# A change to a kernel

A Trainium2 kernel in Tile for eight cores. Each change is traced through the code before it is run; then its result is given, and at the end why.

## The inputs

From the reference program:

~~~python
D_MODEL = 1024
BATCH = 1
SEQ = 2048
DEPTH = 1
N_META = 16
BLOCK = 128
PAD = BLOCK - N_META
HEAD_DIM = 64
SB_HEADS = 8
SB_WIDTH = SB_HEADS * HEAD_DIM
SWA_Q_HEADS = 16
SWA_KV_HEADS = 2
SWA_GROUP = SWA_Q_HEADS // SWA_KV_HEADS
SWA_WIDTH = SWA_Q_HEADS * HEAD_DIM
SWA_KV_WIDTH = SWA_KV_HEADS * HEAD_DIM
WINDOW = 128
ROPE_THETA = 10000.0
RMS_EPS = 1e-6
SPLITS = (SB_WIDTH, SB_WIDTH, SB_WIDTH, SWA_WIDTH, SWA_KV_WIDTH, SWA_KV_WIDTH, SB_WIDTH, SWA_WIDTH, D_MODEL, D_MODEL)
IN_COLS = sum(SPLITS)
kernel_name = "hybrid_stickbreak_swa_sink_gated"
_drawn_inputs = setup_float32
def setup_float32(seed: int = 0) -> dict:
    key = jax.random.key(0)
    ks = jax.random.split(key, 10)
    f32 = jnp.float32
    x = jax.random.normal(ks[0], (BATCH, SEQ, D_MODEL), f32)
    meta_tokens = jax.random.normal(ks[1], (N_META, D_MODEL), f32)
    norm_gain = 1.0 + 0.02 * jax.random.normal(ks[2], (DEPTH, D_MODEL), f32)
    w_in = jax.random.normal(ks[3], (DEPTH, D_MODEL, IN_COLS), f32) * D_MODEL ** -0.5
    w_branch_sb = jax.random.normal(ks[4], (DEPTH, SB_WIDTH, D_MODEL), f32) * SB_WIDTH ** -0.5
    w_branch_swa = jax.random.normal(ks[5], (DEPTH, SWA_WIDTH, D_MODEL), f32) * SWA_WIDTH ** -0.5
    w_out = jax.random.normal(ks[6], (DEPTH, D_MODEL, D_MODEL), f32) * D_MODEL ** -0.5
    attn_sinks = jax.random.normal(ks[7], (DEPTH, SWA_Q_HEADS), f32)
    final_norm_gain = 1.0 + 0.02 * jax.random.normal(ks[8], (D_MODEL,), f32)
    return {"x": x, "meta_tokens": meta_tokens, "norm_gain": norm_gain, "w_in": w_in,
            "w_branch_sb": w_branch_sb, "w_branch_swa": w_branch_swa, "w_out": w_out,
            "attn_sinks": attn_sinks, "final_norm_gain": final_norm_gain}
def setup_float32(seed=0):
    import zlib
    import numpy as np
    out = dict(_drawn_inputs(seed))
    spreads = {}
    factors = {'meta_tokens': 4.942, 'norm_gain': 8.0, 'attn_sinks': 8.0, 'final_norm_gain': 3.0}
    for name, (base, spread) in spreads.items():
        noise = np.random.default_rng([zlib.crc32(name.encode()), seed]).standard_normal(out[name].shape)
        drawn = base * np.exp(spread * noise) if base else spread * noise
        out[name] = __import__('jax').numpy.asarray(drawn.astype(out[name].dtype))
    for name, factor in factors.items():
        out[name] = (out[name] * factor).astype(out[name].dtype)
    return out
def setup_inputs():
    return {k: jnp.asarray(v).astype(jnp.bfloat16) for k, v in setup_float32(0).items()}
~~~

## The kernel

This version passes the check below. Lines that stand in the diff are not repeated here, as marked.

~~~python
import numpy as np
import concourse.bass as bass
import concourse.tile as tile
from concourse import mybir
DT = mybir.dt
ALU = mybir.AluOpType
ACT = mybir.ActivationFunctionType
F32, BF16, F16 = DT.float32, DT.bfloat16, DT.float16
GROUPS = [list(range(8))]
NB = 16
T = 2176
PAD = 112
NEG = -1.0e30
O_SBQ, O_SBK, O_SBV, O_SWQ, O_SWK, O_SWV, O_SBZ, O_SWZ, O_GSB, O_GSW = (
    0, 512, 1024, 1536, 2560, 2688, 2816, 3328, 4352, 5376)
def input_shard_spec():
    return {"attn_sinks": (None, ("core_a", "core_b", "hbm"))}
def _tables():
    half = 32
# ... lines 20 to 31 stand in the diff
    perm[swap, k] = 1.0
    ident = np.eye(128, dtype=np.float16)
    i = np.arange(128)[:, None]
    j = np.arange(256)[None, :]
# ... lines 36 to 59 stand in the diff
    with es:
        cst = es.enter_context(tc.tile_pool(name="cst", bufs=1))
        big = es.enter_context(tc.tile_pool(name="big", bufs=1))
        wk = es.enter_context(tc.tile_pool(name="wk", bufs=2))
        sm = es.enter_context(tc.tile_pool(name="sm", bufs=4))
        fw = es.enter_context(tc.tile_pool(name="fw", bufs=1))
        ps_t = es.enter_context(tc.tile_pool(name="ps_t", bufs=2, space=bass.MemoryType.PSUM))
        ps_p = es.enter_context(tc.tile_pool(name="ps_p", bufs=2, space=bass.MemoryType.PSUM))
# ... lines 68 to 200 stand in the diff
                phase["prev"], phase["cur"], phase["kind"] = phase["cur"], [], kind
            for p in phase["prev"]:
                tc.add_manual_dep(inst.ins, p.ins.name, mybir.DependencyInfo(mybir.DependencyClass.NoSync, mybir.DependencyReason.DATA), reason="act table")
            phase["cur"].append(inst)
        def swa(b0):
            mx = sm.tile([128, 4, 2], F32, name="mx")
            nmx = sm.tile([128, 4, 2], F32, name="nmx")
            den = sm.tile([128, 4, 2], F32, name="den")
            sk = sm.tile([128, 4, 2], F32, name="sk")
            rd = sm.tile([128, 4, 2], F32, name="rd")
            po4 = ps_o.tile([128, 4, 128], F32, name="po")
# ... lines 212 to 219 stand in the diff
                    nc.vector.tensor_tensor_reduce(smk[:, h, :], sc[:, 256 * h:256 * h + 256], mask[:], 0.125,
                                                   sinkf[:, h:h + 1], ALU.add, ALU.max, mx[:, i, h:h + 1])
                nc.vector.tensor_scalar(nmx[:, i, :], mx[:, i, :], -1.0, None, ALU.mult)
                pe = wk.tile([128, 2, 256], BF16, name="pe")
                for h in range(2):
                    act_phase("exp", nc.scalar.activation(pe[:, h, :], smk[:, h, :], ACT.Exp, bias=nmx[:, i, h:h + 1],
                                                          accum_out=den[:, i, h:h + 1]))
                pt = ps_t.tile([128, 8, 128], BF16, name="pt")
                for q in range(4):
                    nc.tensor.transpose(pt[:, q, :], pe[:, q // 2, 128 * (q % 2):128 * (q % 2) + 128], identb[:])
                pT = wk.tile([128, 4, 128], BF16, name="pT")
# ... lines 231 to 237 stand in the diff
            nc.vector.tensor_tensor(den[:], den[:], sk[:], ALU.add)
            nc.vector.tensor_scalar(den[:], den[:], 2.0, None, ALU.mult)
            nc.vector.reciprocal(rd[:], den[:])
            for i in range(4):
                for h in range(2):
# ... lines 243 to 267 stand in the diff
                n = min(8, nk - c)
                pt = ps_t.tile([128, 8, 128], BF16, name="pt")
                for q in range(n):
# ... lines 271 to 398 stand in the diff
~~~

## The check

Each version is built for the chip and then run in the instruction-level simulator with its race detector on. The run must end, and the outputs must be finite and agree with the reference within bounds. A version can fail by a data race, a semaphore race, a deadlock, NaN or inf, wrong values, a read of memory that it has not written, or a refusal by the build. The simulator fills memory that was never written with NaN and refuses most reads of bytes that still belong to an earlier tile. Tile gives a tile its slot at its first write; tiles of one tag take their slots in the order in which the code first writes them, while other ready work may be reordered; a deadlock over slots is found when the kernel is built.

## Change 1, to the kernel above

~~~diff
--- before.py
+++ after.py
@@ -20,12 +20,12 @@
     inv = 10000.0 ** (-np.arange(half, dtype=np.float64) / half)
     pos = np.arange(T, dtype=np.float64) - PAD
     ang = inv[:, None] * pos[None, :]
-    cos = np.cos(ang)
-    sin = np.sin(ang)
-    c = np.concatenate([cos, cos], 0)
-    s = np.concatenate([-sin, sin], 0)
-    cos_t = np.concatenate([c, c], 0).astype(np.float16)
-    sin_t = np.concatenate([s, s], 0).astype(np.float16)
+    c = np.concatenate([np.cos(ang), np.cos(ang)], 0)
+    s = np.concatenate([-np.sin(ang), np.sin(ang)], 0)
+    c2 = np.concatenate([c, c], 0)
+    s2 = np.concatenate([s, s], 0)
+    cs_t = np.stack([c2[:, 128:], s2[:, 128:]], 1).astype(np.float16)
+    cs_r = np.stack([c2.T, s2.T], 1).astype(np.float16)
     k = np.arange(128)
     swap = (k // 64) * 64 + (k % 64 + 32) % 64
     perm = np.zeros((128, 128), np.float16)
@@ -36,24 +36,30 @@
     ok = (128 + i - j >= 0) & (128 + i - j < 128)
     m_sw = np.where(ok, 0.0, NEG).astype(np.float32)
     m_sw0 = np.where(ok & (j >= PAD), 0.0, NEG).astype(np.float32)
-    return cos_t, sin_t, perm, ident, m_sw, m_sw0
+    return cs_t, cs_r, perm, ident, m_sw, m_sw0
 def kernel(tc, ins, outs):
+    import ml_dtypes
     nc = tc.nc
     out = outs[0]
     x = ins["x"]
     w_in = ins["w_in"]
-    cos_np, sin_np, perm_np, ident_np, m_sw_np, m_sw0_np = _tables()
-    import ml_dtypes
+    cst_np, csr_np, perm_np, ident_np, m_sw_np, m_sw0_np = _tables()
     j = np.arange(128)
     m_sb_np = np.where(j[None, :] >= j[:, None], NEG, 0.0).astype(ml_dtypes.bfloat16)
-    d_cos = nc.inline_tensor(cos_np, name="c_cos")
-    d_sin = nc.inline_tensor(sin_np, name="c_sin")
+    d_cst = nc.inline_tensor(cst_np, name="c_cst")
+    d_csr = nc.inline_tensor(csr_np, name="c_csr")
     d_perm = nc.inline_tensor(perm_np, name="c_perm")
     d_id = nc.inline_tensor(ident_np, name="c_id")
     d_idb = nc.inline_tensor(ident_np.astype(ml_dtypes.bfloat16), name="c_idb")
     d_msw = nc.inline_tensor(m_sw_np, name="c_msw")
     d_msw0 = nc.inline_tensor(m_sw0_np, name="c_msw0")
     d_msb = nc.inline_tensor(m_sb_np, name="c_msb")
+    groups = [(4, 4), (8, 4), (12, 4), (0, 4)]
+    qs = sorted({8 // nb for _, nb in groups})
+    d_eq = {}
+    for q in qs:
+        R = 128 // q
+        d_eq[q] = nc.inline_tensor((j[:, None] % R == j[None, :] % R).astype(np.float32), name=f"c_eq{q}")
     pid = nc.sync.partition_id()
     from contextlib import ExitStack
     es = ExitStack()
@@ -68,133 +74,194 @@
         ps_z = es.enter_context(tc.tile_pool(name="ps_z", bufs=2, space=bass.MemoryType.PSUM))
         ps_o = es.enter_context(tc.tile_pool(name="ps_o", bufs=2, space=bass.MemoryType.PSUM))
         ecm = ExitStack()
-        xp = ecm.enter_context(tc.tile_pool(name="xp", bufs=2))
         ea = ecm.enter_context(tc.tile_pool(name="ea", bufs=1))
-        ew1 = ecm.enter_context(tc.tile_pool(name="ew1", bufs=1))
-        xsp = ecm.enter_context(tc.tile_pool(name="xsp", bufs=4))
         ew = ecm.enter_context(tc.tile_pool(name="ew", bufs=2))
+        xrow = x[0].rearrange("(b r p) d -> p b r d", b=2, r=8)
+        xs = [ea.tile([128, 1024], BF16, name=f"xs{i}") for i in range(3)]
+        nc.sync.dma_start(out=xs[1][:], in_=xrow[:, 0, bass.ds(pid, 1), :])
+        nc.sync.dma_start(out=xs[2][:], in_=xrow[:, 1, bass.ds(pid, 1), :])
         ident = cst.tile([128, 128], F16, name="ident")
-        identb = cst.tile([128, 128], BF16, name="identb")
+        nc.gpsimd.dma_start(out=ident[:], in_=d_id[:, :])
+        mhalf = cst.tile([128, 1], F32, name="mhalf")
+        nc.gpsimd.memset(mhalf[:], -0.5)
+        nc.vector.memset(xs[0][:], 0.0)
+        nc.gpsimd.dma_start(out=xs[0][PAD:128, :], in_=ins["meta_tokens"][:, :])
+        gk = cst.tile([128, 8], BF16, name="gk")
+        gkf = cst.tile([128, 8], F32, name="gkf")
+        nc.gpsimd.dma_start(out=gk[:], in_=ins["norm_gain"].rearrange("o (k p) -> p (o k)", p=128))
+        wv = w_in[0].rearrange("(k p) c -> p k c", p=128)
+        wqkv = wv[:, :, 0:1536].rearrange("p k (s c) -> p k s c", s=3)
+        wst = ea.tile([128, 8, 512], BF16, name="wst")
+        wkst = ea.tile([128, 8, 256], BF16, name="wkst")
+        nc.gpsimd.dma_start(out=wkst[:], in_=wv[:, :, O_SWK:O_SWK + 256])
+        nc.sync.dma_start(out=wst[:, :, 0:64], in_=wqkv[:, :, 0, bass.ds(pid * 64, 64)])
+        nc.sync.dma_start(out=wst[:, :, 64:128], in_=wqkv[:, :, 1, bass.ds(pid * 64, 64)])
+        nc.sync.dma_start(out=wst[:, :, 128:256], in_=wv[:, :, bass.ds(pid * 128 + O_SWQ, 128)])
+        csr = ea.tile([128, 3, 2, 128], F16, name="csr")
+        nc.sync.dma_start(out=csr[:, 1:3, :, :], in_=d_csr[128:, :, :].rearrange(
+            "(b r p) s c -> p b r (s c)", b=2, r=8)[:, :, bass.ds(pid, 1), :])
+        nc.gpsimd.dma_start(out=csr[:, 0, :, :], in_=d_csr[0:128, :, :])
+        nc.sync.dma_start(out=wst[:, :, 256:320], in_=wqkv[:, :, 2, bass.ds(pid * 64, 64)])
+        nc.sync.dma_start(out=wst[:, :, 320:384], in_=wv[:, :, bass.ds(pid * 64 + O_SBZ, 64)])
+        nc.sync.dma_start(out=wst[:, :, 384:512], in_=wv[:, :, bass.ds(pid * 128 + O_SWZ, 128)])
         perm = cst.tile([128, 128], F16, name="perm")
-        cosT = ea.tile([128, T], F16, name="cosT")
-        sinT = ea.tile([128, T], F16, name="sinT")
+        nc.gpsimd.dma_start(out=perm[:], in_=d_perm[:, :])
+        cs = ea.tile([128, 2, 2048], F16, name="cs")
+        nc.gpsimd.dma_start(out=cs[:], in_=d_cst[:, :, :])
         msw = cst.tile([128, 256], F32, name="msw")
         msw0 = cst.tile([128, 256], F32, name="msw0")
         msb = cst.tile([128, 128], BF16, name="msb")
+        identb = cst.tile([128, 128], BF16, name="identb")
         sink = cst.tile([128, 2], BF16, name="sink")
         sinkf = cst.tile([128, 2], F32, name="sinkf")
-        gk = cst.tile([128, 8], BF16, name="gk")
-        gkf = cst.tile([128, 8], F32, name="gkf")
-        gbc = ea.tile([128, 1024], BF16, name="gbc")
-        fgbc = cst.tile([128, 1024], BF16, name="fgbc")
-        mhalf = cst.tile([128, 1], F32, name="mhalf")
-        xs = {}
-        x0 = xsp.tile([128, 1024], BF16, name="xs")
-        nc.vector.memset(x0[:], 0.0)
-        nc.sync.dma_start(out=x0[PAD:128, :], in_=ins["meta_tokens"][:, :])
-        xs[0] = x0
-        nc.sync.dma_start(out=ident[:], in_=d_id[:, :])
-        nc.gpsimd.memset(mhalf[:], -0.5)
-        wv = w_in[0].rearrange("(k p) c -> p k c", p=128)
-        wqkv = wv[:, :, 0:1536].rearrange("p k (s c) -> p k s c", s=3)
-        wsw = wv[:, :, O_SWK:O_SWK + 256].rearrange("p k (s c) -> p k s c", s=2)
-        wst = ew1.tile([128, 8, 640], BF16, name="wst")
-        nc.gpsimd.dma_start(out=gk[:], in_=ins["norm_gain"].rearrange("o (k p) -> p (o k)", p=128))
-        for s_, dst in ((0, 0), (1, 64), (2, 320)):
-            nc.sync.dma_start(out=wst[:, :, dst:dst + 64], in_=wqkv[:, :, s_, bass.ds(pid * 64, 64)])
-        nc.sync.dma_start(out=wst[:, :, 256:320], in_=wsw[:, :, 0, bass.ds((pid // 4) * 64, 64)])
-        nc.sync.dma_start(out=wst[:, :, 384:448], in_=wsw[:, :, 1, bass.ds((pid // 4) * 64, 64)])
-        nc.sync.dma_start(out=wst[:, :, 128:256], in_=wv[:, :, bass.ds(pid * 128 + O_SWQ, 128)])
-        nc.sync.dma_start(out=wst[:, :, 448:512], in_=wv[:, :, bass.ds(pid * 64 + O_SBZ, 64)])
-        nc.sync.dma_start(out=wst[:, :, 512:640], in_=wv[:, :, bass.ds(pid * 128 + O_SWZ, 128)])
-        nc.vector.tensor_copy(gkf[:], gk[:])
-        W = ea.tile([128, 8, 704], F16, name="W")
-        for k in range(8):
-            nc.vector.tensor_scalar(W[:, k, 0:320], wst[:, k, 0:320], gkf[:, k:k + 1], None, ALU.mult)
-            nc.vector.tensor_scalar(W[:, k, 320:384], wst[:, k, 256:320], gkf[:, k:k + 1], None, ALU.mult)
-            nc.vector.tensor_scalar(W[:, k, 384:704], wst[:, k, 320:640], gkf[:, k:k + 1], None, ALU.mult)
-        nc.gpsimd.dma_start(out=perm[:], in_=d_perm[:, :])
-        nc.gpsimd.dma_start(out=cosT[:], in_=d_cos[:, :])
-        nc.gpsimd.dma_start(out=sinT[:], in_=d_sin[:, :])
         nc.gpsimd.dma_start(out=msw0[:], in_=d_msw0[:, :])
         nc.gpsimd.dma_start(out=sink[:], in_=ins["attn_sinks"][0, :].partition_broadcast(128))
         nc.gpsimd.dma_start(out=msw[:], in_=d_msw[:, :])
         nc.gpsimd.dma_start(out=identb[:], in_=d_idb[:, :])
         nc.gpsimd.dma_start(out=msb[:], in_=d_msb[:, :])
-        nc.vector.tensor_copy(sinkf[:], sink[:])
-        nc.gpsimd.dma_start(out=gbc[:], in_=ins["norm_gain"][0, :].partition_broadcast(128))
-        nc.gpsimd.dma_start(out=fgbc[:], in_=ins["final_norm_gain"][:].partition_broadcast(128))
-        QT = big.tile([128, T], F16, name="QT")
+        eq, gbq, fgq = {}, {}, {}
+        for q in qs:
+            N, R = 1024 // q, 128 // q
+            eq[q] = cst.tile([128, 128], F32, name=f"eq{q}")
+            gbq[q] = cst.tile([128, N], BF16, name=f"gbq{q}")
+            fgq[q] = cst.tile([128, N], BF16, name=f"fgq{q}")
+            nc.gpsimd.dma_start(out=eq[q][:], in_=d_eq[q][:, :])
+            for jq in range(q):
+                rs_ = slice(jq * R, jq * R + R)
+                nc.gpsimd.dma_start(out=gbq[q][rs_, :], in_=ins["norm_gain"][0, jq * N:jq * N + N].partition_broadcast(R))
+                nc.gpsimd.dma_start(out=fgq[q][rs_, :], in_=ins["final_norm_gain"][jq * N:jq * N + N].partition_broadcast(R))
+        QT = big.tile([128, 2048], F16, name="QT")
         KT = big.tile([128, T], F16, name="KT")
-        SQ = big.tile([128, T], F16, name="SQ")
-        KZ = big.tile([128, 2, T], F16, name="KZ")
-        V = big.tile([128, 17, 128], F16, name="V")
+        SQ = big.tile([128, 2, 2048], F16, name="SQ")
+        V = big.tile([128, 17, 64], F16, name="V")
         SZ = big.tile([128, NB, 192], F16, name="SZ")
         OG = big.tile([128, NB, 192], BF16, name="OG")
-        nc.gpsimd.memset(QT[64:128, :], 0.0)
-        nc.gpsimd.memset(KT[64:128, :], 0.0)
-        nc.gpsimd.memset(KZ[64:128, 0, :], 0.0)
-        nc.gpsimd.memset(KZ[0:64, 1, :], 0.0)
-        def rms(xt, junk):
-            ss = sm.tile([128, 1], F32, name="ss")
-            nc.scalar.activation(junk, xt, ACT.Square, accum_out=ss[:])
+        KVL = big.tile([128, 8, 2, 192], F16, name="KVL")
+        KV0 = big.tile([128, 192], F16, name="KV0")
+        Ps = [big.tile([128, T + 8], F32, name=f"P{i}") for i in range(2)]
+        ws = [big.tile([128, T], BF16, name=f"w{i}") for i in range(2)]
+        nc.vector.memset(KT[64:128, :], 0.0)
+        nc.vector.memset(QT[64:128, :], 0.0)
+        def rms_tail(ss_ap):
             ms = sm.tile([128, 1], F32, name="ms")
-            nc.vector.tensor_scalar(ms[:], ss[:], 1.0 / 1024, 1e-6, ALU.mult, ALU.add)
+            nc.vector.tensor_scalar(ms[:], ss_ap, 1.0 / 1024, 1e-6, ALU.mult, ALU.add)
             rs = sm.tile([128, 1], F32, name="rs")
             nc.gpsimd.tensor_tensor(rs[:], ms[:], mhalf[:], ALU.pow)
             return rs
-        def prep(kb, dst):
-            if kb:
-                xt = xsp.tile([128, 1024], BF16, name="xs")
-                nc.sync.dma_start(out=xt[:], in_=x[0, 128 * (kb - 1):128 * kb, :])
-            else:
-                xt = xs[0]
-            xn = xp.tile([128, 1024], F16, name="xn")
-            rs = rms(xt[:], xn[:])
-            nc.vector.tensor_scalar(xn[:], xt[:], rs[:], None, ALU.mult)
+        xT = [ea.tile([128, 8, 128], F16, name=f"xT{i}") for i in range(3)]
+        xg = [ea.tile([128, 8, 1024], F16, name=f"xg{g}") for g in range(2)]
+        def prep(i):
+            xn = ew.tile([128, 1024], F16, name="xn")
+            ss = sm.tile([128, 1], F32, name="ss")
+            nc.scalar.activation(xn[:], xs[i][:], ACT.Square, accum_out=ss[:])
+            rs = rms_tail(ss[:])
+            nc.vector.tensor_scalar(xn[:], xs[i][:], rs[:], None, ALU.mult)
             pt = ps_t.tile([128, 8, 128], F16, name="pt")
             for k in range(8):
                 nc.tensor.transpose(pt[:, k, :], xn[:, 128 * k:128 * (k + 1)], ident[:])
-            if kb % 2:
-                nc.vector.tensor_copy(dst, pt[:])
-            else:
-                nc.scalar.copy(dst, pt[:])
-        def proj_t(xc, c0, n):
-            cs = slice(c0, c0 + n)
+            nc.scalar.copy(xT[i][:, 0:4, :], pt[:, 0:4, :])
+            nc.vector.tensor_copy(xT[i][:, 4:8, :], pt[:, 4:8, :])
+        def bcast(dst, src, **kw):
+            with tc.collective(replica_groups=GROUPS, shared_outs=[dst], sems=1) as cc:
+                (recv,) = cc.sems
+                inc = cc.remote_dma_broadcast_einops(dst, src, remote_sem=recv, **kw)
+                cc.wait_inc(recv, inc, acquire=[dst])
+        for g in range(2):
+            prep(1 + g)
+            bcast(xg[g][:], xT[1 + g][:].rearrange("p k t -> p (k t)"), repeat="R p c -> S p R c")
+        prep(0)
+        nc.gpsimd.memset(SQ[64:128, 0, :], 0.0)
+        nc.gpsimd.memset(SQ[0:64, 1, :], 0.0)
+        for i in range(2):
+            nc.gpsimd.memset(Ps[i][:, T:T + 1], 1.0)
+            nc.gpsimd.memset(ws[i][:, 0:PAD], 0.0)
+        nc.vector.tensor_copy(gkf[:], gk[:])
+        nc.vector.tensor_copy(sinkf[:], sink[:])
+        Wkv = ea.tile([128, 8, 256], F16, name="Wkv")
+        W = ea.tile([128, 8, 512], F16, name="W")
+        for k in range(8):
+            nc.vector.tensor_scalar(Wkv[:, k, :], wkst[:, k, :], gkf[:, k:k + 1], None, ALU.mult)
+        for lo, hi in ((0, 256), (256, 512)):
+            for k in range(8):
+                nc.vector.tensor_scalar(W[:, k, lo:hi], wst[:, k, lo:hi], gkf[:, k:k + 1], None, ALU.mult)
+        KVS = ea.tile([128, 8, 2, 192], F16, name="KVS")
+        KB = ea.tile([128, 2, 192], F16, name="KB")
+        for i in (1, 2, 0):
+            pk = ps_p.tile([128, 512], F32, name="pp")
+            for k in range(8):
+                nc.tensor.matmul(pk[:, :256], xT[i][:, k, :], Wkv[:, k, :], start=k == 0, stop=k == 7)
+            raw = ew.tile([128, 256], F16, name="rawk")
+            nc.scalar.copy(raw[:], pk[:, :256])
+            t1 = ew.tile([128, 128], F16, name="t1k")
+            t2 = ew.tile([128, 128], F16, name="t2k")
+            nc.vector.tensor_tensor(t1[:], raw[:, 0:128], csr[:, i, 0, :], ALU.mult)
+            rsw = raw[:, 0:128].rearrange("p (g h c) -> p g h c", g=2, h=2)[:, :, ::-1, :]
+            nc.vector.tensor_tensor(t2[:].rearrange("p (g h c) -> p g h c", g=2, h=2), rsw,
+                                    csr[:, i, 1, :].rearrange("p (g h c) -> p g h c", g=2, h=2), ALU.mult)
+            kr = ew.tile([128, 2, 2, 64], F16, name="kr")
+            for d in range(2):
+                nc.vector.tensor_tensor(kr[:, :, d, :], t1[:].rearrange("p (g c) -> p g c", g=2),
+                                        t2[:].rearrange("p (g c) -> p g c", g=2), ALU.add)
+            pt = ps_t.tile([128, 8, 128], F16, name="pt")
+            for g in range(2):
+                nc.tensor.transpose(pt[:, g, :], kr[:, g, :, :].rearrange("p d c -> p (d c)"), ident[:])
+            for g in range(2):
+                rv = raw[:, 128 + 64 * g:192 + 64 * g]
+                if i:
+                    nc.scalar.copy(KVS[:, 4 * g:4 * g + 4, i - 1, 0:128], pt[:, g:g + 1, :].to_broadcast([128, 4, 128]))
+                    nc.vector.tensor_copy(KVS[:, 4 * g:4 * g + 4, i - 1, 128:192], rv.unsqueeze(1).to_broadcast([128, 4, 64]))
+                else:
+                    nc.scalar.copy(KB[:, g, 0:128], pt[:, g, :])
+                    nc.vector.tensor_copy(KB[:, g, 128:192], rv)
+        nc.sync.dma_start(out=KV0[:], in_=KB[:, bass.ds(pid // 4, 1), :])
+        bcast(KVL[:].rearrange("p r b c -> p r (b c)"), KVS[:].rearrange("p r b c -> p r (b c)"),
+              rearrange="R p S c -> S p R c")
+        def kv(kb):
+            if kb == 0:
+                return KV0
+            return KVL[:, (kb - 1) % 8, (kb - 1) // 8, :]
+        def proj_t(g, c):
+            c0 = 1024 * g + 512 * c
+            rhs = lambda k: xg[g][:, 4 * c:4 * c + 4, 128 * k:128 * k + 128]
+            sl = slice(c0, c0 + 512)
             pa = ps_p.tile([128, 512], F32, name="pp")
             for k in range(8):
-                nc.tensor.matmul(pa[:, :n], W[:, k, 0:128], xc[:, k, :], start=k == 0, stop=k == 7)
-            nc.scalar.copy(QT[0:64, cs], pa[0:64, :n])
-            nc.vector.tensor_copy(KT[0:64, cs], pa[64:128, :n])
-            for which in range(2):
-                pb = ps_p.tile([128, 512], F32, name="pp")
-                o = 128 + 128 * which
+                nc.tensor.matmul(pa[:], W[:, k, 0:128], rhs(k), start=k == 0, stop=k == 7)
+            nc.scalar.copy(QT[0:64, sl], pa[0:64, :])
+            nc.vector.tensor_copy(KT[0:64, 128 + c0:640 + c0], pa[64:128, :])
+            pb = ps_p.tile([128, 512], F32, name="pp")
+            for k in range(8):
+                nc.tensor.matmul(pb[:], W[:, k, 128:256], rhs(k), start=k == 0, stop=k == 7)
+            raw = ew.tile([128, 512], F16, name="raw")
+            nc.scalar.copy(raw[:], pb[:])
+            pr = ps_p.tile([128, 512], F32, name="pp")
+            nc.tensor.matmul(pr[:], perm[:], raw[:], start=True, stop=True)
+            t1 = ew.tile([128, 512], F16, name="t1")
+            nc.vector.tensor_tensor(t1[:], raw[:], cs[:, 0, sl], ALU.mult)
+            t2 = ew.tile([128, 512], F16, name="t2")
+            nc.vector.tensor_tensor(t2[:], pr[:], cs[:, 1, sl], ALU.mult)
+            nc.vector.tensor_tensor(SQ[0:64, 0, sl], t1[0:64, :], t2[0:64, :], ALU.add)
+            nc.vector.tensor_tensor(SQ[64:128, 1, sl], t1[64:128, :], t2[64:128, :], ALU.add)
+        def proj_r(g, r):
+            b = 8 * g + r
+            pa = ps_p.tile([128, 2, 256], F32, name="pp")
+            for i in range(2):
                 for k in range(8):
-                    nc.tensor.matmul(pb[:, :n], W[:, k, o:o + 128], xc[:, k, :], start=k == 0, stop=k == 7)
-                raw = ew.tile([128, 512], F16, name="raw")
-                nc.scalar.copy(raw[:, :n], pb[:, :n])
-                pr = ps_p.tile([128, 512], F32, name="pp")
-                nc.tensor.matmul(pr[:, :n], perm[:], raw[:, :n], start=True, stop=True)
-                t1 = ew.tile([128, 512], F16, name="t1")
-                nc.vector.tensor_tensor(t1[:, :n], raw[:, :n], cosT[:, cs], ALU.mult)
-                t2 = ew.tile([128, 512], F16, name="t2")
-                nc.vector.tensor_tensor(t2[:, :n], pr[:, :n], sinT[:, cs], ALU.mult)
-                if which == 0:
-                    nc.vector.tensor_tensor(SQ[:, cs], t1[:, :n], t2[:, :n], ALU.add)
-                else:
-                    nc.vector.tensor_tensor(KZ[0:64, 0, cs], t1[0:64, :n], t2[0:64, :n], ALU.add)
-                    nc.vector.tensor_tensor(KZ[64:128, 1, cs], t1[64:128, :n], t2[64:128, :n], ALU.add)
-        def proj_r(xc, j, kb):
-            n = 320 if kb else 128
+                    nc.tensor.matmul(pa[:, i, :], xg[g][:, r + i, 128 * k:128 * k + 128], W[:, k, 256:512],
+                                     start=k == 0, stop=k == 7)
+            nc.vector.tensor_copy(V[:, b + 1:b + 3, :], pa[:, :, 0:64])
+            sg = ew.tile([128, 2, 192], F32, name="sg")
+            nc.scalar.activation(sg[:], pa[:, :, 64:256], ACT.Tanh, scale=0.5)
+            nc.vector.scalar_tensor_tensor(SZ[:, b:b + 2, :], sg[:], 1.0, pa[:, :, 64:256], ALU.add, ALU.mult)
+        def proj_meta():
             pa = ps_p.tile([128, 512], F32, name="pp")
             for k in range(8):
-                nc.tensor.matmul(pa[:, :n], xc[:, k, 128 * j:128 * (j + 1)], W[:, k, 384:384 + n],
-                                 start=k == 0, stop=k == 7)
-            nc.vector.tensor_copy(V[:, kb, :], pa[:, 0:128])
-            if kb:
-                sg = ew.tile([128, 192], F32, name="sg")
-                nc.scalar.activation(sg[:], pa[:, 128:320], ACT.Tanh, scale=0.5)
-                nc.vector.scalar_tensor_tensor(SZ[:, kb - 1, :], sg[:], 1.0, pa[:, 128:320], ALU.add, ALU.mult)
+                nc.tensor.matmul(pa[:, :128], W[:, k, 0:128], xT[0][:, k, :], start=k == 0, stop=k == 7)
+            nc.vector.tensor_copy(KT[0:64, 0:128], pa[64:128, :128])
+            pa = ps_p.tile([128, 512], F32, name="pp")
+            for k in range(8):
+                nc.tensor.matmul(pa[:, :64], xT[0][:, k, :], W[:, k, 256:320], start=k == 0, stop=k == 7)
+            nc.vector.tensor_copy(V[:, 0, :], pa[:, :64])
         phase = {"prev": [], "cur": [], "kind": None}
         def act_phase(kind, inst):
             if phase["kind"] != kind:
@@ -212,8 +279,15 @@
             for i in range(4):
                 b = b0 + i
                 sc = ps_z.tile([128, 512], F32, name="z")
-                nc.tensor.matmul(sc[:], SQ[:, 128 * (b + 1):128 * (b + 2)], KZ[:, :, 128 * b:128 * b + 256],
-                                 start=True, stop=True)
+                for h in range(2):
+                    lq = SQ[:, h, 128 * b:128 * b + 128]
+                    if b % 8:
+                        nc.tensor.matmul(sc[:, 256 * h:256 * h + 256], lq, KVL[:, b % 8 - 1:b % 8 + 1, b // 8, 0:128],
+                                         start=True, stop=True)
+                    else:
+                        for s in range(2):
+                            nc.tensor.matmul(sc[:, 256 * h + 128 * s:256 * h + 128 * s + 128], lq, kv(b + s)[:, 0:128],
+                                             start=True, stop=True)
                 smk = wk.tile([128, 2, 256], F32, name="smk")
                 mask = msw if b else msw0
                 for h in range(2):
@@ -231,7 +305,7 @@
                 nc.vector.tensor_copy(pT[:], pt[:, 0:4, :])
                 for h in range(2):
                     for s in range(2):
-                        nc.tensor.matmul(po4[:, i, 64 * h:64 * h + 64], pT[:, 2 * h + s, :], V[:, b + s, 64:128],
+                        nc.tensor.matmul(po4[:, i, 64 * h:64 * h + 64], pT[:, 2 * h + s, :], kv(b + s)[:, 128:192],
                                          start=s == 0, stop=s == 1)
             for h in range(2):
                 act_phase("exp", nc.scalar.activation(sk[:, :, h], mx[:, :, h], ACT.Exp, bias=sinkf[:, h:h + 1], scale=-1.0))
@@ -243,25 +317,25 @@
                     nc.vector.scalar_tensor_tensor(OG[:, b0 + i, 64 + 64 * h:128 + 64 * h], po4[:, i, 64 * h:64 * h + 64],
                                                    rd[:, i, h:h + 1], SZ[:, b0 + i, 64 + 64 * h:128 + 64 * h],
                                                    ALU.mult, ALU.mult)
+        count = [0]
         def sb(b):
             nk = b + 2
             end = 128 * nk
-            P = wk.tile([128, T + 8], F32, name="P")
-            nc.gpsimd.memset(P[:, end:end + 1], 1.0)
+            P, w = Ps[count[0] % 2], ws[count[0] % 2]
+            count[0] += 1
+            off = T - end
             for c in range(0, nk, 4):
                 lo = max(PAD, 128 * c)
                 hi = min(128 * (c + 4), end)
                 z = ps_z.tile([128, 512], F32, name="z")
                 last = hi == end
-                nc.tensor.matmul(z[:, :hi - lo], QT[:, 128 * (b + 1):128 * (b + 2)], KT[:, lo:hi], start=True, stop=not last)
+                nc.tensor.matmul(z[:, :hi - lo], QT[:, 128 * b:128 * b + 128], KT[:, lo:hi], start=True, stop=not last)
                 if last:
                     nc.tensor.matmul(z[:, hi - lo - 128:hi - lo], identb[:], msb[:], start=False, stop=True)
-                act_phase("sig", nc.scalar.activation(P[:, lo:hi], z[:, :hi - lo], ACT.Sigmoid, scale=-0.125))
-            rev = P[:, PAD:end][:, ::-1]
+                act_phase("sig", nc.scalar.activation(P[:, off + lo:off + hi], z[:, :hi - lo], ACT.Sigmoid, scale=-0.125))
+            rev = P[:, off + PAD:T][:, ::-1]
             nc.vector.tensor_tensor_scan(rev, rev, rev, 1.0, ALU.mult, ALU.bypass)
-            w = wk.tile([128, T], BF16, name="w")
-            nc.gpsimd.memset(w[:, 0:PAD], 0.0)
-            nc.gpsimd.tensor_tensor(w[:, PAD:end], P[:, PAD + 1:end + 1], P[:, PAD:end], ALU.subtract)
+            nc.gpsimd.tensor_tensor(w[:, PAD:end], P[:, off + PAD + 1:T + 1], P[:, off + PAD:T], ALU.subtract)
             po = ps_o.tile([128, 4, 128], F32, name="po")
             wT = wk.tile([128, 17, 128], BF16, name="wT")
             for c in range(0, nk, 8):
@@ -271,128 +345,131 @@
                     nc.tensor.transpose(pt[:, q, :], w[:, 128 * (c + q):128 * (c + q + 1)], identb[:])
                 nc.scalar.copy(wT[:, c:c + n, :], pt[:, :n, :])
             for q in range(nk):
-                nc.tensor.matmul(po[:, 0, 0:64], wT[:, q, :], V[:, q, 0:64], start=q == 0, stop=q == nk - 1)
+                nc.tensor.matmul(po[:, 0, 0:64], wT[:, q, :], V[:, q, :], start=q == 0, stop=q == nk - 1)
             nc.vector.scalar_tensor_tensor(OG[:, b, 0:64], po[:, 0, 0:64], 0.5, SZ[:, b, 0:64], ALU.mult, ALU.mult)
-        fin = {}
-        def finale_pre():
-            xnTs = []
-            for g in range(2):
-                xo = big.tile([128, 1024], BF16, name=f"xo{g}")
-                xg = x[0, 1024 * g:1024 * (g + 1), :].rearrange("(p r) d -> p r d", r=8)
-                nc.sync.dma_start(out=xo[:], in_=xg[:, bass.ds(pid, 1), :])
-                xn = xp.tile([128, 1024], F16, name="xn")
-                rs = rms(xo[:], xn[:])
-                nc.vector.scalar_tensor_tensor(xn[:], xo[:], rs[:], gbc[:], ALU.mult, ALU.mult)
-                pt = ps_t.tile([128, 8, 128], F16, name="pt")
+        own = {}
+        def rms_own(src, q, junk):
+            ss = sm.tile([128, 1], F32, name="ss")
+            nc.scalar.activation(junk, src, ACT.Square, accum_out=ss[:])
+            pq = ps_o.tile([128, 4, 128], F32, name="po")
+            nc.tensor.matmul(pq[:, 0, 0:1], eq[q][:], ss[:], start=True, stop=True)
+            return rms_tail(pq[:, 0, 0:1])
+        def own_x(lo, nb):
+            q, R = 8 // nb, 16 * nb
+            N = 1024 // q
+            xo = big.tile([128, N], BF16, name=f"xo{lo}")
+            src = x[0, 128 * lo:128 * (lo + nb), :].rearrange("(r s) d -> r s d", s=8)
+            for jq in range(q):
+                nc.sync.dma_start(out=xo[jq * R:jq * R + R, :], in_=src[:, bass.ds(pid, 1), jq * N:jq * N + N])
+            xn = fw.tile([128, N], F16, name=f"xno{q}")
+            rs = rms_own(xo[:], q, xn[:])
+            nc.vector.scalar_tensor_tensor(xn[:], xo[:], rs[:], gbq[q][:], ALU.mult, ALU.mult)
+            pt = ps_t.tile([128, 8, 128], F16, name="pt")
+            for i in range(N // 128):
+                nc.tensor.transpose(pt[:, i, :], xn[:, 128 * i:128 * i + 128], ident[:])
+            xnT = big.tile([128, N // 128, 128], F16, name=f"xnT{lo}")
+            nc.vector.tensor_copy(xnT[:], pt[:, :N // 128, :])
+            own[lo] = (xo, xnT)
+        def cols(t, q, k, R):
+            n = 8 // q
+            return t[:, k % n, (k // n) * R:(k // n) * R + R]
+        def gates(lo, nb):
+            q, R = 8 // nb, 16 * nb
+            N = 1024 // q
+            xo, xnT = own[lo]
+            G = big.tile([128, 2, N], BF16, name=f"G{lo}")
+            for w_ in range(2):
+                pg = ps_p.tile([128, 512], F32, name="pp")
                 for k in range(8):
-                    nc.tensor.transpose(pt[:, k, :], xn[:, 128 * k:128 * (k + 1)], ident[:])
-                xnT = ew.tile([128, 8, 128], F16, name="xnT")
-                nc.vector.tensor_copy(xnT[:], pt[:])
-                xnTs.append(xnT)
-                G = big.tile([128, 2048], BF16, name=f"G{g}")
-                fin[g] = (xo, G)
-            for n in range(4):
-                wg = ew1.tile([128, 8, 512], BF16, tag="wst", name="wg")
-                nc.sync.dma_start(out=wg[:], in_=wv[:, :, O_GSB + 512 * n:O_GSB + 512 * (n + 1)])
-                for g in range(2):
-                    pg = ps_p.tile([128, 512], F32, name="pp")
-                    for k in range(8):
-                        nc.tensor.matmul(pg[:], xnTs[g][:, k, :], wg[:, k, :], start=k == 0, stop=k == 7)
-                    nc.scalar.activation(fin[g][1][:, 512 * n:512 * (n + 1)], pg[:], ACT.Tanh, scale=0.5)
-        def finale(g):
-            xo, G = fin[g]
-            RO = big.tile([128, 8, 192], BF16, name=f"RO{g}")
-            with tc.collective(replica_groups=GROUPS, shared_outs=[RO[:]], sems=1) as cc:
-                (recv,) = cc.sems
-                inc = cc.remote_dma_broadcast_einops(RO[:], OG[:, 8 * g:8 * g + 8, :], remote_sem=recv,
-                                                     rearrange="R (a S) b c -> S (b a) R c")
-                cc.wait_inc(recv, inc, acquire=[RO[:]])
-            ROT = fw.tile([128, 12, 128], BF16, name="ROT")
-            ROb = fw.tile([128, 8, 64], BF16, name="ROb")
+                    for jq in range(q):
+                        c0 = 1024 * w_ + N * jq
+                        nc.tensor.matmul(pg[jq * R:jq * R + R, :N], cols(xnT, q, k, R), Wg[:, k, c0:c0 + N],
+                                         start=k == 0, stop=k == 7)
+                nc.scalar.activation(G[:, w_, :], pg[:, :N], ACT.Tanh, scale=0.5)
+            own[lo] = (xo, G)
+        ROs = {}
+        def exchange(lo, nb):
+            RO = big.tile([16 * nb, 8, 192], BF16, name=f"RO{lo}")
+            bcast(RO[:], OG[:, lo:lo + nb, :], rearrange="R (a S) b c -> S (b a) R c")
+            ROs[lo] = RO
+        def finale(lo, nb):
+            q, R = 8 // nb, 16 * nb
+            N = 1024 // q
+            RO = ROs[lo]
+            xo, G = own[lo]
+            ROT = fw.tile([128, 12, R], BF16, name=f"ROT{q}")
+            ROb = fw.tile([R, 8, 64], BF16, name=f"ROb{q}")
             nc.vector.tensor_copy(ROb[:], RO[:, :, 0:64])
+            pt = ps_t.tile([128, 12, R], BF16, tag="pt", name="pt")
+            for i in range(8):
+                nc.tensor.transpose(pt[:, 4 + i, :], RO[:, i, 64:192], identb[0:R, 0:R])
+            for i in range(4):
+                nc.tensor.transpose(pt[:, i, :], ROb[:, 2 * i:2 * i + 2, :].rearrange("p a c -> p (a c)"), identb[0:R, 0:R])
+            nc.scalar.copy(ROT[:, 4:12, :], pt[:, 4:12, :])
+            nc.vector.tensor_copy(ROT[:, 0:4, :], pt[:, 0:4, :])
+            M = fw.tile([128, N], BF16, name=f"M{q}")
+            M2 = fw.tile([128, N], BF16, name=f"M2{q}")
+            for Wx, k0, nk, dst, gi in ((Ws, 4, 8, M2, 1), (Wb, 0, 4, M, 0)):
+                py = ps_p.tile([128, 512], F32, name="pp")
+                for k in range(nk):
+                    for jq in range(q):
+                        nc.tensor.matmul(py[jq * R:jq * R + R, :N], ROT[:, k0 + k, :], Wx[:, k, jq * N:jq * N + N],
+                                         start=k == 0, stop=k == nk - 1)
+                nc.vector.scalar_tensor_tensor(dst[:], G[:, gi, :], 1.0, py[:, :N], ALU.add, ALU.mult)
+            nc.vector.tensor_tensor(M[:], M[:], M2[:], ALU.add)
             pt = ps_t.tile([128, 8, 128], BF16, name="pt")
-            for q in range(4):
-                nc.tensor.transpose(pt[:, q, :], ROb[:, 2 * q:2 * q + 2, :], identb[:])
-            nc.vector.tensor_copy(ROT[:, 0:4, :], pt[:, 0:4, :])
-            pt = ps_t.tile([128, 8, 128], BF16, name="pt")
-            for q in range(8):
-                nc.tensor.transpose(pt[:, q, :], RO[:, q, 64:192], identb[:])
-            nc.scalar.copy(ROT[:, 4:12, :], pt[:])
-            M = fw.tile([128, 1024], BF16, name="M")
-            M2 = fw.tile([128, 1024], BF16, name="M2")
-            for n in range(2):
-                ns = slice(512 * n, 512 * n + 512)
-                py = ps_p.tile([128, 512], F32, name="pp")
-                for k in range(4):
-                    nc.tensor.matmul(py[:], ROT[:, k, :], Wb[:, k, ns], start=k == 0, stop=k == 3)
-                nc.vector.scalar_tensor_tensor(M[:, ns], G[:, ns], 1.0, py[:], ALU.add, ALU.mult)
-                py = ps_p.tile([128, 512], F32, name="pp")
-                for k in range(8):
-                    nc.tensor.matmul(py[:], ROT[:, 4 + k, :], Ws[:, k, ns], start=k == 0, stop=k == 7)
-                nc.vector.scalar_tensor_tensor(M2[:, ns], G[:, 1024 + 512 * n:1536 + 512 * n], 1.0, py[:], ALU.add, ALU.mult)
-                nc.vector.tensor_tensor(M[:, ns], M[:, ns], M2[:, ns], ALU.add)
-            pt = ps_t.tile([128, 8, 128], BF16, name="pt")
-            for q in range(8):
-                nc.tensor.transpose(pt[:, q, :], M[:, 128 * q:128 * (q + 1)], identb[:])
-            MT = fw.tile([128, 8, 128], BF16, name="MT")
-            nc.vector.tensor_copy(MT[:], pt[:])
-            H = fw.tile([128, 1024], F32, name="H")
-            for n in range(2):
-                ns = slice(512 * n, 512 * n + 512)
-                py = ps_p.tile([128, 512], F32, name="pp")
-                for k in range(8):
-                    nc.tensor.matmul(py[:], MT[:, k, :], Wo[:, k, ns], start=k == 0, stop=k == 7)
-                nc.vector.scalar_tensor_tensor(H[:, ns], py[:], 0.5, xo[:, ns], ALU.mult, ALU.add)
-            rs = rms(H[:], M2[:])
-            FO = fw.tile([128, 1024], BF16, tag="M", name="FO")
-            nc.vector.scalar_tensor_tensor(FO[:], H[:], rs[:], fgbc[:], ALU.mult, ALU.mult)
-            ALL = late.tile([128, 8, 1024], BF16, name="ALL")
-            with tc.collective(replica_groups=GROUPS, shared_outs=[ALL[:]], sems=1) as cc:
-                (recv,) = cc.sems
-                inc = cc.remote_dma_broadcast_einops(ALL[:], FO[:], remote_sem=recv, repeat="R p c -> S p R c")
-                cc.wait_inc(recv, inc, acquire=[ALL[:]])
-            nc.sync.dma_start(out=out[0, 1024 * g:1024 * (g + 1), :].rearrange("(p r) d -> p r d", r=8), in_=ALL[:])
-        x0T = ea.tile([128, 8, 128], F16, name="x0T")
-        prep(0, x0T[:])
-        proj_t(x0T, 0, 128)
-        proj_r(x0T, 0, 0)
-        def prep_chunk(c):
-            xc = xp.tile([128, 8, 512], F16, name="xc")
-            for jj in range(4):
-                prep(4 * c + 1 + jj, xc[:, :, 128 * jj:128 * (jj + 1)])
-            return xc
-        def proj(c, xc):
-            proj_t(xc, 128 + 512 * c, 512)
-            for jj in range(4):
-                proj_r(xc, jj, 4 * c + 1 + jj)
-        xc = prep_chunk(0)
-        proj(0, xc)
-        xc = prep_chunk(1)
+            for i in range(N // 128):
+                nc.tensor.transpose(pt[:, i, :], M[:, 128 * i:128 * i + 128], identb[:])
+            MT = fw.tile([128, N // 128, 128], BF16, name=f"MT{q}")
+            nc.vector.tensor_copy(MT[:], pt[:, :N // 128, :])
+            H = fw.tile([128, N], F32, name=f"H{q}")
+            py = ps_p.tile([128, 512], F32, name="pp")
+            for k in range(8):
+                for jq in range(q):
+                    nc.tensor.matmul(py[jq * R:jq * R + R, :N], cols(MT, q, k, R), Wo[:, k, jq * N:jq * N + N],
+                                     start=k == 0, stop=k == 7)
+            nc.vector.scalar_tensor_tensor(H[:], py[:, :N], 0.5, xo[:], ALU.mult, ALU.add)
+            rs = rms_own(H[:], q, M2[:])
+            FO = fw.tile([128, N], BF16, name=f"FO{q}")
+            nc.vector.scalar_tensor_tensor(FO[:], H[:], rs[:], fgq[q][:], ALU.mult, ALU.mult)
+            ALL = late.tile([128, 8, N], BF16, name=f"ALL{q}")
+            bcast(ALL[:], FO[:], repeat="R p c -> S p R c")
+            dst = out[0, 128 * lo:128 * (lo + nb), :].rearrange("(r s) d -> r s d", s=8)
+            for jq in range(q):
+                nc.sync.dma_start(out=dst[:, :, jq * N:jq * N + N], in_=ALL[jq * R:jq * R + R, :, :])
+        proj_meta()
+        for c in range(2):
+            proj_t(0, c)
+        for r in range(0, 8, 2):
+            proj_r(0, r)
         swa(0)
-        proj(1, xc)
-        xc = prep_chunk(2)
         swa(4)
-        for b in range(4):
-            sb(b)
-        proj(2, xc)
-        xc = prep_chunk(3)
         for b in range(4, 8):
             sb(b)
-        proj(3, xc)
-        finale_pre()
+        for c in range(2):
+            proj_t(1, c)
+        for r in range(0, 8, 2):
+            proj_r(1, r)
+        swa(8)
+        swa(12)
+        exchange(4, 4)
         ecm.close()
         late = es.enter_context(tc.tile_pool(name="late", bufs=1, reuse_waits="tile"))
+        Wg = late.tile([128, 8, 2048], BF16, name="Wg")
+        nc.sync.dma_start(out=Wg[:], in_=wv[:, :, O_GSB:O_GSB + 2048])
+        for lo, nb in groups:
+            own_x(lo, nb)
         Wb = late.tile([128, 4, 1024], BF16, name="Wb")
         Ws = late.tile([128, 8, 1024], BF16, name="Ws")
         Wo = late.tile([128, 8, 1024], BF16, name="Wo")
         nc.sync.dma_start(out=Wb[:], in_=ins["w_branch_sb"][0].rearrange("(k p) c -> p k c", p=128))
         nc.sync.dma_start(out=Ws[:], in_=ins["w_branch_swa"][0].rearrange("(k p) c -> p k c", p=128))
         nc.sync.dma_start(out=Wo[:], in_=ins["w_out"][0].rearrange("(k p) c -> p k c", p=128))
-        swa(8)
-        swa(12)
-        sb(8)
-        sb(9)
-        finale(0)
-        for b in range(10, 16):
-            sb(b)
-        finale(1)
+        for lo, nb in groups[1:]:
+            for b in range(lo, lo + nb):
+                sb(b)
+            exchange(lo, nb)
+        for lo, nb in groups:
+            gates(lo, nb)
+        for lo, nb in groups:
+            finale(lo, nb)
~~~

### Trace

1. Hunks in order.
 - Tables: `cs_t` is [128, 2, 2048] and `cs_r` is [2176, 2, 128].
 - Setup: `groups`, `d_eq`. Pools `xp`, `ew1` and `xsp` go; `ea` and `ew` stay.
 - Loads: `xs`, `wkst`, `wst`, `csr`, `cs`, `eq`, `gbq`, `fgq`.
 - `big`: zero-padded `SQ`, plus `KVL`, `KV0`, `Ps`, `ws`.
 - `prep` runs on three blocks per core, then `bcast` to `xg`. K and V of the window branch go through `KVS`, `KB` and a second exchange.
 - `proj_t`, `proj_r`, `proj_meta` take new indices.
 - `swa`: operands come from `SQ`/`KVL`/`kv`. `sb`: P is right aligned.
 - Finale: four groups of four blocks, `own_x`, `gates`, `exchange`, `finale`. `Wg` sits in `late`.

2. Tables. `cs_t` drops the first 128 positions, so column 0 is x row 0, which matches `cs[:, 0, sl]` with `sl` starting at 1024g+512c. `d_csr[128:]` as "(b r p)" gives core pid blocks pid and 8+pid, the same split as `xrow`. Source [128, 2, 1, 256] goes to target [128, 2, 2, 128]: 512 elements a partition on both sides, in the same order. The differing shape relies on the builder matching element counts. The passing code already loads [128, 1, 1024] into [128, 1024], a milder case.

3. First exchange. `xs[0]` is zeroed over all rows, then rows 112..127 are loaded; Tile orders the overlap. `xT[1+g]` is [p, k, t], and "R p c -> S p R c" puts core R's 1024 values in `xg[g][:, R, :]`. In `proj_t(0,0)`, `xg[0][:, 0:4, 128k:128k+128]` gives 4×128 = 512 columns, blocks 0..3. In `proj_t(1,1)`, R = 4..7 gives tokens 1536..2047, and KT receives columns 1664..2175, the last being T-1. KT columns 0..127 come from `proj_meta`. Every KT column has a writer; rows 64..127 are memset.

4. Rotation in rows. `raw[:, 0:128]` splits as g=2, h=2, c=32, and `[:, :, ::-1, :]` swaps the halves. The factor is [-sin, sin], so the first half gets x1·cos − x2·sin, as the permutation matmul does. `kr` holds each group's 64 values twice, and its transpose gives K on partitions 0..63 and again on 64..127. Q of head 0 sits in `SQ[0:64, 0]` and of head 1 in `SQ[64:128, 1]`, with both other halves zeroed. A 128-row contraction therefore selects one head.

5. Is the K/V destination right? `KVS[:, 4*g:4*g+4, i-1, :]` is the slice for cores 4g..4g+3, whose 16 query heads at two a core use KV head pid//4. "R p S c -> S p R c" makes `KVL[:, r, b]` block 8b+r, hence kb = 8b+r+1. `kv(kb)` uses (kb-1)%8 and (kb-1)//8, which agrees. Trips: b=0 takes the slow branch, KV0 and KVL[0,0]. b=5 takes indices 4:6 at b//8=0, i.e. kb 5 and 6. b=8 takes kb 8 (index 7,0) and kb 9 (index 0,1). b=15 takes 6:8 at 1, kb 15 and 16. All are written.

6. PSUM for `sc`. Up to four matmuls with start=True share one bank. By the Trainium skill's PSUM page, start clears bits and not data, and each region here is one complete matmul, so nothing is lost. `pa` in `proj_r` finishes group i=0 before i=1 starts. The banks count 2+2+2+2 = 8. `pt` at [128, 12, 64] BF16 is 1536 bytes, inside 2 KiB.

7. `sb`. For b=4, nk=6, end=768, off=1408. P is written from 1520 to 2176, column T holds 1.0, and `rev` covers 1520..2175. The subtraction reads 1521..2176 and 1520..2175: 656 elements, equal to w[112:768]. For b=15, off=0 and 112..2175 is used. Nothing overwrites column T, since off+hi ≤ T and `rev` stops at T. Columns 0..111 of w stay zero because later writes start at PAD. Two buffers alternate as before, and Tile orders reuse.

8. Groups. nb=4 gives q=2, R=64, N=512. "(a S) b c -> S (b a)" sends p=8a+S of block b to row 16b+a, so its token is 8(16b+a)+S, matching "(r s) d" with s=pid. OG blocks 4..7 are finished by swa(4) and sb(4..7) before `exchange(4,4)`. Blocks 8..15 and 0..3 follow their own sb calls, and swa(8), swa(12) and swa(0) come earlier.

9. Folded rows. `own_x` puts columns 512jq.. on partitions 64jq... `eq` has ones where p%64 agrees, so the matmul sums both halves of each row. `cols` picks chunk k%4 and partition half k//4: k=5 gives chunk 1, columns 64:128, features 512+128 = 640 = 128·5. The outputs `pg[0:64]` and `pg[64:128]` are accumulated in interleaved order, each with start at k=0. Zero regions are per bank × quadrants written, so quadrants 0,1 and 2,3 are independent, and distinct column tiles may share a bank. Each output is 512 fp32, one bank.

10. Finale. RO [64, 8, 192] is transposed with `identb[0:64, 0:64]`, each result being 128×64. M2 is read before it serves as the squares' junk, and the one-slot tags are reused in order. The vector operands `pa`, `py` and `pq` put one PSUM tensor in each instruction. GpSimd touches only SBUF. The pow reads `ms`, which the vector engine copied out of PSUM.

11. Activation phases and slots. `act_phase` edges point only to instructions traced earlier. `po` is taken by `rms_own` inside `own_x`, after swa(12) has taken its own. No cycle forms.

12. Space. `big`: 4096+4352+8192+2176+6144+6144+6144+384+17472+8704 = 63808; xo, xnT, G, RO for four groups add 4096+4096+8192+12288, making 92480. `cst` is about 5792, `wk` 16896, `sm` 1024, `fw` 9728. `ea`: 6144+8192+4096+1536+8192+6144+32768+4096+8192+6144+768 = 86272. `ew` is 16384. The sum is 228576 bytes against 229376 active and 212992 after the descriptor scratch. If every tag is reserved from the start, this exceeds the smaller figure by 15584.

13. Are all those tags live with `ea`? xo, xnT and G (16384), three of four RO (9216) and all of `fw` (9728) are first written after `ecm.close()`, 35328 together. Without them the early peak is 193248, which fits. The late phase has 81920 in `late` plus 125920 elsewhere, 207840, which also fits. Whether a pool reserves tags not yet written is builder behaviour that the lines do not show, so the suspicion of a refusal stays open.

14. Weighing. Data flow, indices, initialisation, zero regions and exchange layouts close. The riskiest new access is the read of `KVL` across eight cores, closed by `cc.wait_inc(recv, inc, acquire=[dst])`. The one open danger is a refusal for space, which depends on how `big` and `fw` are reserved. The forecast is a pass, with a build refusal as the main alternative.

Verdict before the run: it passes the check (chance of passing: 64 in 100).

### Result

The version was refused by the build.

~~~text
ValueError: Not enough space for pool "ew" with 16 kb per partition, max_allocated=0 in MemoryType.SB. There was 0.625 kb per partition left
Pool allocated at kernel.py:87
~~~

## Trying a fix

Steps 12 and 13 found this: unwritten tags are reserved too. Pool "ew" asks 16 KiB, 0.625 KiB remains, so 15744 bytes must come free, near step 12's 15584. Moving `xo`, `xnT` and `G` into `late` frees 16384; `fw` alone holds only 9728.

~~~diff
--- before.py
+++ after.py
@@ -358,5 +358,5 @@
             q, R = 8 // nb, 16 * nb
             N = 1024 // q
-            xo = big.tile([128, N], BF16, name=f"xo{lo}")
+            xo = late.tile([128, N], BF16, name=f"xo{lo}")
             src = x[0, 128 * lo:128 * (lo + nb), :].rearrange("(r s) d -> r s d", s=8)
             for jq in range(q):
@@ -368,5 +368,5 @@
             for i in range(N // 128):
                 nc.tensor.transpose(pt[:, i, :], xn[:, 128 * i:128 * i + 128], ident[:])
-            xnT = big.tile([128, N // 128, 128], F16, name=f"xnT{lo}")
+            xnT = late.tile([128, N // 128, 128], F16, name=f"xnT{lo}")
             nc.vector.tensor_copy(xnT[:], pt[:, :N // 128, :])
             own[lo] = (xo, xnT)
@@ -378,5 +378,5 @@
             N = 1024 // q
             xo, xnT = own[lo]
-            G = big.tile([128, 2, N], BF16, name=f"G{lo}")
+            G = late.tile([128, 2, N], BF16, name=f"G{lo}")
             for w_ in range(2):
                 pg = ps_p.tile([128, 512], F32, name="pp")
~~~

Before `ecm.close()`, 17024 bytes stand against the 16384 of `ew`, leaving 640. Afterwards `late` needs 98304, and the room given back by `ea` and `ew` is about 103296. `own_x` and `gates` run only after `late` opens. The new tiles overlie tiles of `ea` and `ew`, so their first writes wait for the last uses of the tiles on their bytes. A second fault in the exchanges or the folded finale may still show, since no simulation has run; a pass is somewhat likelier. Chance of passing: 69 in 100.

The patched version passed the check.

The run confirms that moving `xo`, `xnT` and `G` into `late` frees enough; the patched version was not run on a chip. The patch cures the shortage and keeps the change. These tiles' first writes now wait for the last uses of the tiles of `ea` and `ew` on their bytes. The try's 103296 is the whole room for `late`: `ea` and `ew` give back 102656 of it, and 640 were free already. "Steps 12 and 13 found this" overstates step 13, which left the suspicion open. Opening `fw` after `ecm.close()` could widen the 640-byte margin.

## Why change 1 failed

A pool needs its full size when it is allocated, including tags whose first write comes much later. The rule follows from the message and the sums: the pools ahead of `ew` add up to 212192 of about 208 KiB usable, the SBUF page's figure, and 160 bytes of the message's remainder stay unexplained. Before the change `big` held `xo` and `G` for two groups in the same bytes as now, `RO` took half as many, and `xnT` sat in `ew`. Most of the growth is in the short-lived pools, whose sum rises from 74752 to 102656 bytes, with `xg` alone at 32768.

On a chip. The build refuses this version, so no program exists and nothing reaches a chip.

The trace in hindsight. Step 13 went wrong. It took tiles "first written after `ecm.close()`" out of step 12's sum, judged that the early peak fits and left reservation open as unknown builder behaviour; step 14 then forecast a pass. First write decides when a tile gets a slot inside its pool, not how large the pool is. The printed code pointed there: `big` and `fw` are opened before `ea` and `ew` and stay open to the end, while `late` is opened only after `ecm.close()`, an arrangement that makes sense if a pool holds its space for its whole life. The patched version relies on just that arrangement. Step 12's excess of 15584 differs from the reported shortage by the same unexplained 160 bytes, and the full 224 KiB that it quoted beside the usable size was not the limit. Step 5 also miscounts: cores 4g..4g+3 hold 8 query heads at two a core, not 16, which leaves its mapping to KV head pid//4 intact.

To carry over. When a change adds or enlarges SBUF tiles, add up the largest tile of every tag times `bufs` over all pools open at once, including tags written only later, against the roughly 208 KiB usable.
